# A change to a kernel

A Trainium2 kernel in Tile. Each change is traced through the code before it is run; then its result is given, and at the end why.

## The inputs

From the reference program:

~~~python
D_MODEL = 1024
BATCH = 1
SEQ = 256
DEPTH = 2
N_HEADS = 16
HEAD_DIM = D_MODEL // N_HEADS
CONV_WIDTH = 31
D_FF = ((8 * D_MODEL // 3) + 127) // 128 * 128
N_EXPERTS = 8
TOP_K = 2
Q_BLOCK = 128
EPS = 1e-6
N_A_LAYERS = (DEPTH + 1) // 2
N_B_LAYERS = DEPTH - N_A_LAYERS
N_DENSE = (DEPTH + 1) // 2
N_MOE = DEPTH // 2
FORGET_BIAS_MEAN = 2.0
DEPTH_2 = 1
HEAD_DIM_2 = 64
MIX_WIDTH = D_MODEL
ATT_HEADS = 8
GDN_HEADS = 8
ATT_WIDTH = ATT_HEADS * HEAD_DIM_2
GDN_WIDTH = GDN_HEADS * HEAD_DIM_2
MOBA_BLOCK = 256
MOBA_TOPK = 3
MOBA_QCHUNK = 32
GDN_CHUNK = 64
CONV_WIDTH_2 = 4
D_FF_2 = 4 * D_MODEL
REL_BUCKETS = 32
REL_MAX_EXACT = 16
REL_MAX_DIST = 128
IN_SIZES = [ATT_WIDTH, ATT_WIDTH, ATT_WIDTH, 3 * GDN_WIDTH, GDN_WIDTH, GDN_HEADS, GDN_HEADS]
IN_COLS = sum(IN_SIZES)
_drawn_inputs = setup_inputs
def setup_inputs(seed=0):
    out = dict(first_inputs(seed))
    for name, value in second_inputs(seed + 1).items():
        if name != "x":
            out[name + "_2"] = value
    return out
def setup_inputs(seed=0):
    import zlib
    import numpy as np
    out = dict(_drawn_inputs(seed))
    spreads = {}
    factors = {}
    for name, (base, spread) in spreads.items():
        noise = np.random.default_rng([zlib.crc32(name.encode()), seed]).standard_normal(out[name].shape)
        drawn = base * np.exp(spread * noise) if base else spread * noise
        out[name] = __import__('jax').numpy.asarray(drawn.astype(out[name].dtype))
    for name, factor in factors.items():
        out[name] = (out[name] * factor).astype(out[name].dtype)
    return out
~~~

## The kernel

This version passes the check below. Parts that the changes do not touch are left out, as marked.

~~~python
from contextlib import ExitStack
import concourse.bass as bass
import concourse.tile as tile
from concourse import mybir
from concourse._compat import with_exitstack
F32 = mybir.dt.float32
F32R = mybir.dt.float32r
I32 = mybir.dt.int32
AF = mybir.ActivationFunctionType
ALU = mybir.AluOpType
AX = mybir.AxisListType
P = 128
T = 256
D = 1024
KD = D // P
FF = 2816
FF2 = 4096
NE = 8
NH = 16
NH2 = 8
CW = 31
CPAD = CW
SPAN = CW + 1 - 4 + T
# ... lines 24 to 32 left out
    parts = []
# ... lines 34 to 57 left out
    nmain = pos
# ... lines 59 to 85 left out
_MAIN, _COLS, _LEVEL, _LV, _OH, _SEL = _const_tables()
@with_exitstack
def kernel_body(ctx: ExitStack, tc: tile.TileContext, ins: dict, out: bass.AP):
    nc = tc.nc
    pe, act, dve, pool = nc.tensor, nc.scalar, nc.vector, nc.gpsimd
    cpool = ctx.enter_context(tc.tile_pool(name="consts", bufs=1))
    wpool = ctx.enter_context(tc.tile_pool(name="wstream", bufs=4))
    apool = ctx.enter_context(tc.tile_pool(name="acts", bufs=22))
    kpool = ctx.enter_context(tc.tile_pool(name="work", bufs=2))
    spool = ctx.enter_context(tc.tile_pool(name="small", bufs=2))
    psum = ctx.enter_context(tc.tile_pool(name="psum", bufs=4, space=bass.MemoryType.PSUM))
    dpool = ctx.enter_context(tc.tile_pool(name="scratch", bufs=1, space=bass.MemoryType.DRAM))
    uid = [0]
    def nm(s):
        uid[0] += 1
        return f"{s}_{uid[0]}"
    def b4(s, dt=F32, cols=1024):
        return apool.tile([P, cols], dt, tag="b4", name=nm(s))
    def bank(s, tag="mm"):
        return psum.tile([P, 512], F32, tag=tag, name=nm(s))
    def wk(s, cols, dt=F32, rows=P):
        if cols <= 256:
            return kpool.tile([rows, cols], dt, tag="t1", name=nm(s), bufs=7)
        assert cols <= 518
        return kpool.tile([rows, cols], dt, tag="t2", name=nm(s), bufs=9)
    def sm(s, cols, rows=P, bufs=None):
        return spool.tile([rows, cols], F32, tag=s, name=nm(s), **({"bufs": bufs} if bufs else {}))
    def f(ap):
        return ap.bitcast(F32)
    def v3(t, n):
        return t.rearrange("p (a b) -> p a b", b=n)
    last_pe, last_exp = [None], [None]
    def mm(o, l, r, start, stop):
        last_pe[0] = pe.matmul(o, l, r, start=start, stop=stop, skip_group_check=True).ins
    def transpose(o, src):
        last_pe[0] = pe.transpose(o, src, ident).ins
# ... lines 122 to 125 left out
    def tt(o, a, b, op, eng=None):
        return (eng or dve).tensor_tensor(out=o, in0=a, in1=b, op=op)
    def stt(o, a, s, b, op0, op1, **kw):
        return dve.scalar_tensor_tensor(o, a, s, b, op0=op0, op1=op1, **kw)
    def ts(o, a, s1, s2, op0, op1=None, eng=None):
        if op1 is None:
            return (eng or dve).tensor_scalar(o, a, s1, None, op0=op0)
        return (eng or dve).tensor_scalar(o, a, s1, s2, op0=op0, op1=op1)
    def split(hi, lo, src, eng=None):
        return act.activation(hi, src, AF.Copy), tt(lo, src, f(hi), ALU.subtract, eng)
    nmain = _MAIN.shape[1]
    cm = cpool.tile([P, nmain + _NVEC], F32, name="cm")
    nc.sync.dma_start(cm[:, 0:P], ins["c_main"][:, 0:P])
    xs = []
    for tb in range(2):
# ... lines 141 to 147 stand in the diff
    ident = C("ident")
# ... lines 149 to 156 stand in the diff
    def late(fn):
        if anchor[0] is None:
            return fn()
        with tc.issue_after(anchor[0]):
            return fn()
# ... lines 162 to 166 left out
    def load_rest():
        nc.sync.dma_start(cm[:, P:nmain], ins["c_main"][:, P:])
# ... lines 169 to 176 left out
    RAW_BUFS, HL_BUFS, CV = 4, 6, 1024
    def wraw(ap):
        raw = wpool.tile([P, 2048], F32, tag="raw", name=nm("raw"), bufs=RAW_BUFS)
        nc.sync.dma_start(raw, ap)
        return [raw[:, c:c + CV] for c in range(0, 2048, CV)]
    def wraw_act(ap):
        raw = [b4("raw") for _ in range(2)]
# ... lines 184 to 186 left out
    def wload(ap, n, eng=None, raw=None, act_slots=False):
        raw = raw or wraw(ap)
        H, L = [], []
        for e, r in zip(eng if isinstance(eng, tuple) else (eng, eng), raw):
            if act_slots:
                hi, lo = b4("whi", F32R), b4("wlo", F32R)
            else:
                hi = wpool.tile([P, CV], F32R, tag="whi", name=nm("whi"), bufs=HL_BUFS)
                lo = wpool.tile([P, CV], F32R, tag="wlo", name=nm("wlo"), bufs=HL_BUFS)
            with ExitStack() as order:
                for i in hold:
                    order.enter_context(tc.issue_after(i))
                split(hi, lo, r, e)
            for j in range(0, CV, n):
                H.append(hi[:, j:j + n])
                L.append(lo[:, j:j + n])
        return H, L
    def wcols(w, c, eng=None):
        return wload(w[c], 256, eng)
    def wrows(w, c, eng=None):
        return wload(w[c], D, eng)
    def lin_feat(ps_, W, hT):
        for nb in range(2):
            lin_part(ps_[:, nb * T:(nb + 1) * T], W, hT, nb, range(KD))
# ... lines 211 to 214 left out
    def lin_first(tag, W, hT):
        ps_ = [bank(tag)[:, :T] for _ in range(2)]
        for ks in (range(KD // 2), range(KD // 2, KD)):
            for nb in range(2):
                lin_part(ps_[nb], W, hT, nb, ks)
        return ps_
# ... lines 221 to 226 left out
    def lin_small_mm(w, n, hT, R, scale=1.0):
        raw = wpool.tile([P, 2048], F32, tag="raw", name=nm("raw"), bufs=RAW_BUFS)
        nc.sync.dma_start(raw[:, :D], w)
        hi = wpool.tile([P, CV], F32R, tag="whi", name=nm("whi"), bufs=HL_BUFS)
        lo = wpool.tile([P, CV], F32R, tag="wlo", name=nm("wlo"), bufs=HL_BUFS)
        split(hi, lo, raw[:, :D])
        ps_ = bank("psm")
# ... lines 234 to 237 left out
    def lin_tok(ps_, W, hT, n=256):
        for tb in range(2):
# ... lines 240 to 253 left out
    def rsqrt_mean(ss, tb, scale=1.0 / D):
        vv = sm("var", 1, bufs=4)
        varop[0] = ts(vv, ss, scale, EPS, ALU.mult, ALU.add).ins
        r = sm(f"rstd{tb}", 1)
        anchor[0] = pool.tensor_tensor(out=r, in0=vv, in1=mhalf, op=ALU.pow).ins
        return r
    def square_sum(ss, src):
        j = b4("junk")
        act.activation(j[:, :src.shape[-1]], src, AF.Square, accum_out=ss)
    def hT_tiles(s):
        hi = [b4(s + "hi", F32R) for _ in range(2)]
        lo = [b4(s + "lo", F32R) for _ in range(2)]
        return hi, lo
    def hT_view(hi, lo):
        return ([v3(hi[k // 4], T)[:, k % 4, :] for k in range(KD)],
                [v3(lo[k // 4], T)[:, k % 4, :] for k in range(KD)])
    class Feed:
        def __init__(self, *gains):
            self.gains, self.views, self.wait, self.rs, self.bc = gains, None, [], [None, None], {}
            self.early, self.pre = {}, {}
            self.stats, self.stats_late = [], False
        def piece(self, tb, half, x):
            if self.views is None:
                self.views = [hT_view(*hT_tiles("h")) for _ in self.gains]
            ps_ = bank("tr", "acc")
            for i in range(4):
                transpose(ps_[:, i * P:(i + 1) * P], x[:, half * 512 + i * P:half * 512 + (i + 1) * P])
            self.convert(0, tb, half, ps_)
            self.wait += [(g, tb, half, ps_) for g in range(1, len(self.gains))]
            if half == 1:
# ... lines 284 to 289 stand in the diff
                square_sum(ss[:, tb:tb + 1], x)
            self.set_rs(self.rsqrt2(ss, 1.0 / D))
        def rsqrt2(self, ss, scale):
            vv, r = sm("var2", 2), sm("rstd2", 2)
            varop[0] = ts(vv, ss, scale, EPS, ALU.mult, ALU.add).ins
# ... lines 295 to 298 left out
        def convert(self, g, tb, half, ps_):
            hi, lo = self.views[g]
            o = slice(tb * P, (tb + 1) * P)
            parts = [(half * 4 + i, ps_[:, i * P:(i + 1) * P]) for i in range(4)]
            for k, src in parts:
                h = act.activation(hi[k][:, o], src, AF.Copy, scale=self.gains[g](k))
            for k, src in parts:
                l = stt(lo[k][:, o], src, self.gains[g](k), f(hi[k][:, o]), ALU.mult, ALU.subtract)
            if g == 0 and tb and half:
                hold[:] = [h.ins, l.ins]
        def load(self):
            self.pre, self.early = {key: w() for key, w in self.early.items()}, {}
# ... lines 311 to 336 stand in the diff
            self.wait = []
        def stat(self, tb, x):
            ss = sm("ss", 1, bufs=4)
            square_sum(ss, x)
            self.rs[tb] = rsqrt_mean(ss, tb)
# ... lines 342 to 348 stand in the diff
                act.activation(t, self.bc["ps"][:, :T], AF.Copy, scale=scale)
                self.bc[scale] = t
            return self.bc[scale]
        def R2(self, scale=1.0):
# ... lines 353 to 359 stand in the diff
        def quarter(tb, nh):
            s, c = slice(tb * P, (tb + 1) * P), slice(nh * 512, (nh + 1) * 512)
            for i in range(2):
                mm3(acc[tb][nh], (kt[i][0][:, s], kt[i][1][:, s]), (W[0][i][:, c], W[1][i][:, c]),
                    first and i == 0, i == 1)
        def give_after(q, t):
            with ExitStack() as order:
                if give and taken.get(t):
# ... lines 368 to 381 stand in the diff
        new = [b4("x") for _ in range(2)]
        def take(tb, nh):
            c = slice(nh * 512, (nh + 1) * 512)
            return tt(new[tb][:, c], acc[tb][nh], x[tb][:, c], ALU.add).ins
        return new, (take, lambda tb, nh: nxt.piece(tb, nh, new[tb]))
    def add_normed(acc, g, x, nxt):
        new = [b4("x") for _ in range(2)]
        mg = [b4("mg") for _ in range(2)]
        ss = [sm(f"pss{tb}", 2) for tb in range(2)]
        def take(tb, nh):
            c = slice(nh * 512, (nh + 1) * 512)
            square_sum(ss[tb][:, nh:nh + 1], acc[tb][nh])
            if nh == 0:
                ts(ss[tb][:, 0:1], ss[tb][:, 0:1], 1.0 / D, EPS, ALU.mult, ALU.add)
            else:
                sv, r = sm("psv", 1), sm(f"rstdp{tb}", 1)
                stt(sv, ss[tb][:, 1:2], 1.0 / D, ss[tb][:, 0:1], ALU.mult, ALU.add)
                pool.tensor_tensor(out=r, in0=sv, in1=mhalf, op=ALU.pow)
            tt(mg[tb][:, c], acc[tb][nh], g[:, c], ALU.mult)
            if nh == 0:
                return
            for h in range(2):
                c = slice(h * 512, (h + 1) * 512)
                stt(new[tb][:, c], mg[tb][:, c], r, x[tb][:, c], ALU.mult, ALU.add)
                if not nxt:
                    (nc.sync if h else nc.scalar).dma_start(out[tb * P:(tb + 1) * P, c], new[tb][:, c])
            if nxt and tb:
                for q in ((0, 0), (1, 0), (0, 1), (1, 1)):
                    nxt.piece(*q, new[q[0]])
        return new, (take, None)
    rsel = []
    def row_sel():
        if not rsel:
            rsel.append(cpool.tile([P, 16], F32R, name="rsel"))
# ... lines 416 to 428 left out
        act.activation(e, ab, AF.Exp, scale=-1.0)
# ... lines 430 to 479 left out
    def rows_all(acc, W, hT, done, nxt, ahead=(), begin=0):
# ... lines 481 to 490 left out
    def conv_block(x, feed, nxt):
        hT = feed.views[0]
        w_in = ins["conv_w_in"]
        us = [b4("u", cols=2 * (CPAD + T)) for _ in range(4)]
        uv = []
# ... lines 496 to 500 left out
        cv = [v3(co[c // 4], T)[:, c % 4, :] for c in range(8)]
# ... lines 502 to 505 left out
        def shift(cb, scr, two):
            U = [v3(b4("ush")[:, :2 * SPAN], SPAN) for _ in range(2)] if two else [v3(
                wpool.tile([P, 2048], F32, tag="raw", name=nm("ush"), bufs=RAW_BUFS)[:, :4 * SPAN], SPAN)]
# ... lines 509 to 515 left out
            shifted[cb] = [t[:, g, :] for t in U for g in range(n)]
        def taps_pe(cb):
            pc = bank("pc")
            S, U = v3(diag[cb], 32), shifted[cb]
# ... lines 520 to 522 left out
            return pc[:, :T]
        def project(i):
            return [feed.take(("in", 4 * j + i), lambda: wcols(w_in, 4 * j + i, dve)) for j in range(2)]
        def stationaries(i):
            for cb in (2 * i, 2 * i + 1):
# ... lines 528 to 538 stand in the diff
                shift(cb, scr, i == 2)
            stationaries(i)
        pm = bank("pm", "acc")
        sig = [None]
        def first_taps(cb):
            act.activation(cv[cb], taps_pe(cb), AF.Identity, bias=V("conv_b_dw", cb))
        def mean_part(cb):
# ... lines 546 to 554 stand in the diff
                for cb in range(2):
                    first_taps(cb)
            gate_pair(i, ps_)
        with tc.issue_after(sig[0]):
            act.activation(warm, C("eps"), AF.Silu)
# ... lines 560 to 563 left out
        first_taps(3)
        pst = [[bank("pv", "acc") for _ in range(2)] for _ in range(2)]
        one = C("ones")[:, 0:1]
        def total(w, src, first, last):
            for tb in range(2):
# ... lines 569 to 575 stand in the diff
        pc = taps_pe(4)
        mean_part(2)
        mean_part(3)
        act.activation(m4, pm[:, :T], AF.Copy, scale=-1.0 / 512)
        center(4, pc)
        pc = taps_pe(5)
        for g in range(2):
            c, q = co[0][:, g * 512:(g + 1) * 512], sq[0][:, g * 512:(g + 1) * 512]
            tt(v3(c, T), v3(c, T), m4[:, None, :].to_broadcast([P, 2, T]), ALU.add)
            act.activation(q, c, AF.Square)
            tt(q[:, :T], q[:, :T], q[:, T:], ALU.add)
        center(5, pc)
        ahead = [wload(None, D, dve, raws[0])]
        pc = taps_pe(6)
        for cb in (4, 5):
# ... lines 591 to 603 left out
    def conv_tail(x, cv, pst, ahead, raw, nxt):
# ... lines 605 to 608 left out
        for tb in range(2):
            ts(nmean[:, tb:tb + 1], pst[0][tb][:, 0:1], -1.0 / D, None, ALU.mult)
        tt(msq, nmean, nmean, ALU.mult)
        ts(msq, msq, -EPS, None, ALU.add)
        for tb in range(2):
            varop[0] = stt(var[:, tb:tb + 1], pst[1][tb][:, 0:1], 1.0 / D, msq[:, tb:tb + 1], ALU.mult, ALU.subtract).ins
        anchor[0] = pool.tensor_tensor(out=rr, in0=var, in1=mhalf.to_broadcast([P, 2]), op=ALU.pow).ins
        tt(shift_, nmean, rr, ALU.mult)
        for i, c in enumerate((rr, shift_)):
            for tb in range(2):
                mm(pr[:, i * T + tb * P:i * T + (tb + 1) * P], c[:, tb:tb + 1].to_broadcast([P, P]), ident, True, True)
        hi, lo = hT_tiles("c")
# ... lines 621 to 629 stand in the diff
        bo = bc4("bo", "conv_b_out")
        for tb in range(2):
            t = b4("xb")
            tt(t, x[tb], bo, ALU.add)
            xb.append(t)
        cT = hT_view(hi, lo)
        acc = new_acc()
        new, done = add_residual(acc, xb, nxt)
        with tc.issue_after(anchor[0]):
            rows_all(acc, lambda i: wload(ins["conv_w_out"][i], D, None, raw if i == 1 else None), cT, done, nxt, ahead)
        return new
    def ffn_block(x, feed, nxt):
        hT = feed.views[0]
        wg, wu, wd = ins["ffn_w_gate"], ins["ffn_w_up"], ins["ffn_w_down"]
        acc = new_acc()
        n = FF // 256
        new, done = add_residual(acc, x, nxt)
        pend = None
        def down(c, kt):
            W = wrows(wd, c)
            if nxt and c == n - 1:
                nxt.load()
            if c < n - 1:
                lin_rows(acc, W, kt, c == 0)
# ... lines 654 to 664 stand in the diff
            hi = wk("fhi", 512, F32R)
            lo = wk("flo", 512, F32R)
            split(hi, lo, sg)
            if pend:
                down(*pend)
            pend = (c, [(hi[:, j * T:(j + 1) * T], lo[:, j * T:(j + 1) * T]) for j in range(2)])
        down(*pend)
# ... lines 672 to 698 left out
    def att_values(hp, probs, vtok, ohi, olo):
        po = bank("po", "acc")
        pTs = []
        for j in range(2):
            pt = bank("pt")
# ... lines 704 to 714 left out
    def forget_block(x, feed, nxt):
        hkv, hq = feed.views
        w_kvf = ins["w_kvf"]
        wq = ins["w_q"]
        vt = [b4("v") for _ in range(2)]
        kTt = [b4("kT") for _ in range(2)]
# ... lines 721 to 728 left out
        pend = {}
# ... lines 730 to 742 left out
        def forget_gates(nls):
# ... lines 744 to 748 left out
            act.activation(nlc[:, P:], pc[:, P:384], AF.Copy)
            for r in (slice(32, 64), slice(96, 128)):
                tt(nlc[r, P:], pc[r, P:384], f(nlc[r, P:]), ALU.subtract)
            pool.tensor_copy(nlc[:, 0:P], f(nlc[:, P:T]))
        def add_bias(o, h):
            s = slice(h % 2 * 64, h % 2 * 64 + 64)
            mm(o, row_sel()[s, h:h + 1].to_broadcast([64, P]), nlc[s], True, False)
        def values(hp):
# ... lines 757 to 764 stand in the diff
            lin_feat(ps_, wcols(wq, i), hq)
            tt(v3(half(qTt, i), T), v3(ps_, T), feed.R2(0.125), ALU.mult)
        def v_chunk(i):
            ps_ = bank("pv")
            lin_tok(ps_, wcols(w_kvf, 4 + i), hkv)
            for tb in range(2):
                act.activation(vt[tb][:, i * 256:(i + 1) * 256], ps_[:, tb * 256:(tb + 1) * 256], AF.Copy,
                               scale=feed.rs[tb])
        def scores(hp):
            c = slice(hp % 2 * T, (hp % 2 + 1) * T)
            pend[hp] = att_scores(hp, half(qTt, hp // 2)[:, c], half(kTt, hp // 2)[:, c], add_bias,
# ... lines 776 to 784 left out
        acc = new_acc()
        new, done = add_residual(acc, x, nxt)
        rows_all(acc, lambda i: wrows(ins["w_o"], i), oT, done, nxt)
        return new
    NCH = FF // 256
    moe_gu, moe_d = ins["moe_w_gu"], ins["moe_w_down"]
    class RouteFeed(Feed):
        def __init__(self):
            super().__init__()
            self.rw = sm("rw", KD * NE, bufs=1)
            late(lambda: pool.dma_start(self.rw, ins["router_w"]))
            p0 = nmain + _VPOS["ffn_norm"] + KD
            tt(v3(self.rw, NE), v3(self.rw, NE), cm[:, p0:p0 + KD][:, :, None].to_broadcast([P, KD, NE]), ALU.mult, pool)
            self.xh, self.xl = [], []
# ... lines 799 to 830 stand in the diff
        lg = sm("lg", 16, bufs=1)
        sel = sm("sel", 16, bufs=1)
        m8 = sm("m8", 16, bufs=1)
        for tb in range(2):
            c = slice(tb * NE, (tb + 1) * NE)
            with tc.issue_after(varop[0]):
                stt(lg[:, c], feed.pl[:, c], rs[tb], rbias, ALU.mult, ALU.add)
            dve.max(out=m8[:, c], in_=lg[:, c])
        a = v3(lg, NE)[:, :, None, :].to_broadcast([P, 2, NE, NE])
        b = v3(lg, NE)[:, :, :, None].to_broadcast([P, 2, NE, NE])
        gt_, eq_ = wk("rk_gt", 128), wk("rk_eq", 128)
        g4, e4 = [t.rearrange("p (t a b) -> p t a b", t=2, a=NE) for t in (gt_, eq_)]
# ... lines 843 to 862 left out
        def gather(G, n, hi, lo):
            per = 512 // n
            for b in range(KD // per):
                ps_ = bank("xg")
                parts = [(b * per + i, ps_[:, i * n:(i + 1) * n]) for i in range(per)]
# ... lines 868 to 873 left out
                for k, o in parts:
                    stt(lo[k], o, ffn_gain(k), f(hi[k]), ALU.mult, ALU.subtract)
        def scatter_mat(G, GT, r, ps_):
            for tb in range(2):
                pe.transpose(ps_[:, tb * P:(tb + 1) * P], f(G[tb]), ident)
            for tb in range(2):
                mm(ps_[:, 256:257], f(G[tb]), rs[tb], tb == 0, tb == 1)
            act.activation(GT, ps_[:, :T], AF.Copy)
            act.activation(r, ps_[:, 256:257], AF.Copy)
        def gated(sg, pgu, r):
            act.activation(sg, pgu[:, 0:256], AF.Silu, scale=r)
            stt(sg, pgu[:, 256:512], r, sg, ALU.mult, ALU.mult)
        def scatter(acc, yhi, ylo, GT, gate, bk, after=None):
# ... lines 887 to 902 stand in the diff
            mm(pn[:, 0:NE], C("ones"), sel[:, NE:16], False, True)
            cnt = sm("cnt", NE, bufs=1)
            dve.tensor_copy(cnt, pn[:, 0:NE])
            cmax = sm("cmax", 1, bufs=1)
            dve.tensor_reduce(out=cmax, in_=cnt, axis=AX.X, op=MX)
            cint = spool.tile([P, 1], I32, tag="cint", name="cint", bufs=1)
            dve.tensor_copy(cint, cmax)
            def run():
                most = nc.values_load(cint[0:1, 0:1], min_val=0, max_val=T, skip_runtime_bounds_check_because=
                                      "a count of at most 256 tokens, used in a comparison only")
                with tc.If(most > P):
                    pk = sm("pk", 32, bufs=1)
                    pk3 = v3(pk, 4)
# ... lines 916 to 920 left out
                    g2, xh, xl, wh, wl, mt = [b4("ov", F32R) for _ in range(6)]
                    wr, sg = b4("ovw"), b4("ovs")[:, 0:256]
# ... lines 923 to 930 left out
                    with tc.For_i(0, NE) as ev:
# ... lines 932 to 936 left out
                        def half(w, c, h):
                            if w is moe_gu:
                                src = w[bass.ds(ev, 1)].rearrange("e c h p n -> (e c h) p n")[2 * c + h // 2]
                            else:
                                src = w[bass.ds(ev, 1)].rearrange("e c p n -> (e c) p n")[c]
                            h = h % 2
                            nc.sync.dma_start(wr, src[:, h * 1024:(h + 1) * 1024])
                            split(wh, wl, wr)
                        for c in range(NCH):
# ... lines 946 to 954 left out
                            for j in range(2):
                                half(moe_d, c, j)
                                s = slice(j * P, (j + 1) * P)
                                for nh in range(2):
                                    cc = slice(nh * 512, (nh + 1) * 512)
# ... lines 960 to 964 left out
        def start(e):
            if e % 2 == 0:
                jobs["G"] = one_hots(e)
                hi, lo = [[b4("xg", F32R) for _ in range(2)] for _ in range(2)]
                jobs["pair"] = [[t[k // 4][:, (k % 4) * 256:(k % 4 + 1) * 256] for k in range(KD)] for t in (hi, lo)]
                gather(jobs["G"], 256, *jobs["pair"])
            o = slice((e % 2) * P, (e % 2 + 1) * P)
            J = dict(xg=[[t[:, o] for t in h] for h in jobs["pair"]], r=sm("rse", 1, bufs=3),
                     GT=kpool.tile([P, T], F32R, tag="gt", name=nm("GT"), bufs=2),
                     acc=[bank("acc", "acc") for _ in range(2)])
            scatter_mat([t[:, o] for t in jobs["G"]], J["GT"], J["r"], bank("gt"))
            jobs[e] = J
# ... lines 977 to 996 stand in the diff
        pend = None
        start(0)
        for e in range(NE):
            for c in range(NCH):
                J = jobs[e]
                pgu = bank("pgu")
                for m in range(2):
                    W = feed.take((m, e, c), lambda: wload(moe_gu[e][c][m], 512))
                    for j in range(4):
                        k = 4 * m + j
                        mm3(pgu, (J["xg"][0][k], J["xg"][1][k]), (W[0][j], W[1][j]), k == 0, k == KD - 1)
                    if m == 0 and pend:
# ... lines 1009 to 1015 stand in the diff
                    ov = overflow()
                    nm1, den = sm("nm1", 2, bufs=1), sm("den", 2, bufs=1)
                    ex, gates = sm("ex", 16, bufs=1), sm("gates", 16, bufs=1)
                    for tb in range(2):
                        cc = slice(tb * NE, (tb + 1) * NE)
                        ts(nm1[:, tb:tb + 1], m8[:, tb * NE:tb * NE + 1], -1.0, None, ALU.mult)
                        act.activation(ex[:, cc], lg[:, cc], AF.Exp, bias=nm1[:, tb:tb + 1])
                        stt(gates[:, cc], ex[:, cc], 1.0, sel[:, cc], ALU.mult, ALU.mult, accum_out=den[:, tb:tb + 1])
                    dve.reciprocal(out=den, in_=den)
                    for tb in range(2):
                        cc = slice(tb * NE, (tb + 1) * NE)
                        ts(gates[:, cc], gates[:, cc], den[:, tb:tb + 1], None, ALU.mult)
                if (e, c) == (0, 3):
                    ov()
                if e == NE - 1 and c in (1, 4, 7):
# ... lines 1031 to 1040 stand in the diff
            g12 = sm("g12", KD, bufs=1)
            p1_, p2_ = nmain + _VPOS["final_norm"], nmain + _VPOS["pre_mix_norm_2"]
            tt(g12, cm[:, p1_:p1_ + KD], cm[:, p2_:p2_ + KD], ALU.mult, pool)
            super().__init__(lambda k: g12[:, k:k + 1])
            self.xg, self.stats_late = [b4("xgain") for _ in range(2)], True
        def all_stats(self):
            s1, s2, q = [sm(f"fs{i}", 2) for i in range(3)]
            for tb, x in self.stats:
                square_sum(s1[:, tb:tb + 1], x)
                tt(self.xg[tb], x, gfin[0], ALU.mult)
            self.r1 = self.rsqrt2(s1, 1.0 / D)
            for tb in range(2):
                square_sum(s2[:, tb:tb + 1], self.xg[tb])
# ... lines 1054 to 1062 left out
    def mixer_block(x, feed, nxt):
        hT = feed.views[0]
# ... lines 1065 to 1069 left out
        def chunk(i):
            return feed.take(("w", i), lambda: wcols(w, i, dve))
        qkv = [b4("qkv") for _ in range(3)]
        zs = b4("zs")
        aq, ak, av = b4("aq"), b4("ak"), b4("av")
        def gdn_chunk(i):
# ... lines 1076 to 1081 left out
            for c in range(2):
                cb = 2 * i + c
                o = qkv[i // 2][:, ((i % 2) * 2 + c) * T:((i % 2) * 2 + c + 1) * T]
                ts(o, p3_[:, c, 0:T], V("conv_w_2", cb), None, ALU.mult)
                for j in range(1, 4):
                    stt(o, p3_[:, c, j:j + T], V("conv_w_2", j * 12 + cb), o, ALU.mult, ALU.add)
        def silu(i):
            return act.activation(qkv[i], qkv[i], AF.Silu)
        def gate_chunk(i):
            ps_ = bank("pz")
            lin_feat(ps_, chunk(12 + i), hT)
            z = zs[:, i * 512:(i + 1) * 512]
            tt(v3(z, T), v3(ps_, T), feed.R2(), ALU.mult)
# ... lines 1095 to 1100 stand in the diff
        def qk_out(m, i, ps_):
            tt(v3((aq, ak)[m][:, i * 512:(i + 1) * 512], T), v3(ps_, T), feed.R2(1.0 if m else 0.125), ALU.mult)
        def v_chunk(i):
            ps_ = bank("pav")
            lin_tok(ps_, chunk(4 + i), hT)
            for tb in range(2):
                act.activation(av[:, tb * 512 + i * 256:tb * 512 + (i + 1) * 256], ps_[:, tb * 256:(tb + 1) * 256], AF.Copy,
                               scale=feed.rs[tb])
# ... lines 1109 to 1112 left out
        pend = []
        def att_probs(hp):
            pend.append((hp, att_scores(hp, aq[:, hp * T:(hp + 1) * T], ak[:, hp * T:(hp + 1) * T], None, mask_of)))
        def att_out():
            h_, pr = pend.pop(0)
            o = slice(h_ * T, (h_ + 1) * T)
            att_values(h_, pr, [av[:, 0:512], av[:, 512:1024]], ohi[0][:, o], olo[0][:, o])
        def seq(*steps):
            for s_ in steps:
                with tc.issue_after(last_pe[0]):
                    s_()
        first = [qk_mm(0, 0)]
        seq(lambda: first.append(qk_mm(1, 0)))
# ... lines 1126 to 1132 stand in the diff
        pab = bank("pab")
        for tb in range(2):
            pe.transpose(pab[:, tb * 16:(tb + 1) * 16], abT[:16, tb * P:(tb + 1) * P], ident[0:16, 0:16])
        ya = sm("ya", 16, bufs=1)
        beta = sm("beta", 16, bufs=1)
        pab3 = v3(pab[:, :32], 16)
        tt(v3(ya, 8), pab3[:, :, 0:8], dtb[:, None, :].to_broadcast([P, 2, 8]), ALU.add)
        act.activation(v3(beta, 8), pab3[:, :, 8:16], AF.Sigmoid)
# ... lines 1141 to 1144 left out
        stt(v3(gg, 8), v3(gg, 8), -1.0, ea[:, None, :].to_broadcast([P, 2, 8]), ALU.mult, ALU.mult)
        seq(lambda: gdn_chunk(2), lambda: att_probs(0), lambda: v_chunk(0))
        x = feed.base()
        pg = bank("pgc")
        for tb in range(2):
# ... lines 1150 to 1234 left out
        W, V_, WX = b4("Wi"), b4("Vi"), b4("Wx")
# ... lines 1236 to 1311 left out
        acc = [[bank("acc", "acc") for _ in range(2)], None]
# ... lines 1313 to 1331 left out
        acc[1] = [bank("acc", "acc") for _ in range(2)]
# ... lines 1333 to 1421 left out
    def mlp_block(x, feed, nxt):
        hT = feed.views[0]
        gp = bc4("gpost", "post_mlp_norm_2")
        wu, wd = ins["w_up_2"], ins["w_down_2"]
        acc = new_acc()
        n = FF2 // 256
        new, done = add_normed(acc, gp, x, nxt)
        pend = None
        def down(c, kt):
            W = wrows(wd, c)
            if nxt and c == n - 1:
                nxt.load()
            if c < n - 1:
                lin_rows(acc, W, kt, c == 0)
            else:
                finish(acc, W, kt, False, done)
        for c in range(n):
# ... lines 1439 to 1443 left out
            else:
                pu = bank("pu")
                lin_feat(pu, Wu, hT)
                stt(v3(rl, T), v3(pu, T), 0.0, feed.R2(), MX, ALU.mult)
            tt(rl, rl, rl, ALU.mult, pool)
            hi = wk("fhi", 512, F32R)
            lo = wk("flo", 512, F32R)
            split(hi, lo, rl)
            if pend:
                down(*pend)
            pend = (c, [(hi[:, j * T:(j + 1) * T], lo[:, j * T:(j + 1) * T]) for j in range(2)])
        down(*pend)
        return new
    def feed_of(st):
        fd = {"A": lambda: Feed(gain_of("mix_norm")), "B": lambda: Feed(gain_of("ffn_norm")),
# ... lines 1459 to 1465 stand in the diff
                key = ("d" if m == 2 else m, 0, c)
                if i < MOE_HL:
                    fd.early[key] = lambda ap=ap, n=n: wload(ap, n)
                else:
                    def later(ap=ap, n=n):
                        raw = wraw_act(ap)
                        return lambda: wload(None, n, None, raw)
                    fd.early[key] = later
        else:
            for key, w, c in {"B": (("g", "ffn_w_gate", 0), ("u", "ffn_w_up", 0)), "C": (("k", "w_kvf", 0),),
                              "F": (("w", "w_in_2", 0),), "G": (("u", "w_up_2", 0),)}[st]:
                fd.early[key, c] = lambda w=w, c=c: wload(ins[w][c], 256, None, None, fd.soon)
        fd.soon = st == "G"
        return fd
    blocks = [("A", conv_block), ("B", ffn_block), ("C", forget_block), ("D", moe_block), ("F", mixer_block),
              ("G", mlp_block)]
# ... lines 1482 to 1494 stand in the diff
for _n, _k in _VECS:
    _VPOS[_n] = _NVEC
    _NVEC += _k
_ROWS = ["conv_b_out", "final_norm", "post_mix_norm_2", "post_mlp_norm_2"]
_SMALL = {"b_f": (0, 16), "router_b": (16, 8), "dt_bias_2": (24, 8), "A_log_2": (32, 8)}
def _lay_out(inputs):
    import numpy as np
    g = {k: np.asarray(v) for k, v in inputs.items()}
    def cols(w):
        lead, n = w.shape[:-2], w.shape[-1] // 256
        w = w.reshape(lead + (KD, P, n, 256))
# ... lines 1506 to 1528 left out
    feeds = dict(
# ... lines 1530 to 1532 left out
        conv_w_in=cols(g["conv_w_in"][0]), w_q=cols(g["w_q"][0]), ffn_w_gate=cols(g["ffn_w_gate"][0]),
# ... lines 1534 to 1555 left out
~~~

## The check

Each version is built for the chip and then run in the instruction-level simulator with its race detector on. The run must end, and the outputs must be finite and agree with the reference within bounds. A version can fail by a data race, a semaphore race, a deadlock, NaN or inf, wrong values, a read of memory that it has not written, or a refusal by the build. The simulator fills memory that was never written with NaN and refuses most reads of bytes that still belong to an earlier tile. Tile gives a tile its slot at its first write; tiles of one tag take their slots in the order in which the code first writes them, while other ready work may be reordered; a deadlock over slots is found when the kernel is built.

## Change 1, to the kernel above

~~~diff
--- before.py
+++ after.py
@@ -141,7 +141,7 @@
         t = b4("x")
         nc.sync.dma_start(t, ins["x"][tb * P:(tb + 1) * P, :])
         xs.append(t)
-    nc.sync.dma_start(cm[:, nmain:], ins["vecs"])
+    nc.scalar.dma_start(cm[:, nmain:], ins["vecs"])
     def C(name):
         a, b = _COLS[name]
         return cm[:, a:b]
@@ -149,8 +149,6 @@
     def V(name, i):
         p0 = nmain + _VPOS[name] + i
         return cm[:, p0:p0 + 1]
-    def dw(j, c):
-        return V("conv_w_dw", j * KD + c)
     def bcast_load(t, ap1, n):
         pool.dma_start(t, bass.AP(tensor=ap1.tensor, offset=ap1.offset, ap=[[0, P], [1, n]]))
     anchor, varop, hold = [None], [None], []
@@ -284,6 +282,9 @@
                 self.stats.append((tb, x))
                 if tb and not self.stats_late:
                     self.all_stats()
+        def R_late(self):
+            with tc.issue_after(last_pe[0]):
+                return self.R()
         def all_stats(self):
             ss = sm("ss2", 2)
             for tb, x in self.stats:
@@ -311,26 +312,6 @@
         def take(self, key, make):
             w = self.pre.pop(key, make)
             return w() if callable(w) else w
-        def whole(self, x):
-            ss = [sm("ss", 1, bufs=4) for _ in range(2)]
-            for tb in range(2):
-                square_sum(ss[tb], x[tb])
-            xn = [b4("xn") for _ in range(2)]
-            for tb in range(2):
-                r = rsqrt_mean(ss[tb], tb)
-                ts(xn[tb], x[tb], r, None, ALU.mult)
-            self.views = [hT_view(*hT_tiles("h"))]
-            hi, lo = self.views[0]
-            for k in range(KD):
-                if k % 2 == 0:
-                    ps_ = bank("tr", "acc")
-                o = ps_[:, (k % 2) * T:(k % 2 + 1) * T]
-                for tb in range(2):
-                    pe.transpose(o[:, tb * P:(tb + 1) * P], xn[tb][:, k * P:(k + 1) * P], ident)
-                act.activation(hi[k], o, AF.Copy, scale=self.gains[0](k))
-                if k % 2 == 1:
-                    for j, q in ((k - 1, ps_[:, :T]), (k, o)):
-                        stt(lo[j], q, self.gains[0](j), f(hi[j]), ALU.mult, ALU.subtract)
         def rest(self):
             for w in self.wait:
                 self.convert(*w)
@@ -342,7 +323,7 @@
         def R(self, scale=1.0):
             if scale not in self.bc:
                 if "ps" not in self.bc:
-                    self.bc["ps"] = bank("rb")
+                    self.bc["ps"] = bank("rb", "acc" if self.stats_late else "mm")
                     for tb in range(2):
                         mm(self.bc["ps"][:, tb * P:(tb + 1) * P], self.rs[tb].to_broadcast([P, P]), ident, True, True)
                 t = kpool.tile([P, T], F32, tag="R", name=nm("R"), bufs=2)
@@ -353,7 +334,7 @@
             return self.R(scale)[:, None, :].to_broadcast([P, 2, T])
     def gain_of(name, off=0):
         return lambda k: V(name, off + k)
-    QUARTERS = [(tb, nh) for tb in range(2) for nh in range(2)]
+    QUARTERS = [(tb, nh) for nh in range(2) for tb in range(2)]
     def finish(acc, W, kt, first, done):
         take, give = done
         taken = {}
@@ -368,14 +349,15 @@
                     order.enter_context(tc.issue_after(taken[t]))
                 if give:
                     give(*q)
-        for n, q in enumerate(QUARTERS):
+        for n, q in enumerate(QUARTERS if give else sorted(QUARTERS)):
             with tc.issue_after(last_pe[0]):
                 quarter(*q)
             taken[q] = take(*q)
-            if n == 2:
-                with tc.issue_after(last_pe[0]):
-                    give_after((0, 0), (1, 0))
-        for q in QUARTERS[1:]:
+            if give and n == 2:
+                for g in QUARTERS[:2]:
+                    with tc.issue_after(last_pe[0]):
+                        give_after(g, q)
+        for q in QUARTERS[2:]:
             with tc.issue_after(last_pe[0]):
                 give_after(q, (1, 1))
     def add_residual(acc, x, nxt):
@@ -528,11 +510,16 @@
                 diag[cb] = b4("diag")
                 tt(v3(diag[cb], 32), eye, w4[:, cb * 32:(cb + 1) * 32][:, :, None].to_broadcast([P, 32, 32]), ALU.mult)
         def gate_pair(i, ps_):
+            pas, pgs = ps_[0] if i == 0 else [ps_[0][:, c * T:(c + 1) * T] for c in range(2)], ps_[1]
+            if i == 0:
+                feed.R_late()
             for c in range(2):
                 cb = 2 * i + c
-                sg = kpool.tile([P, T], F32, tag="R", name=nm("sg"), bufs=2)
-                sig[0] = act.activation(sg, ps_[1][:, c * T:(c + 1) * T], AF.Sigmoid, bias=V("conv_b_in", 8 + cb)).ins
-                stt(uv[cb][:, CPAD:], ps_[0][:, c * T:(c + 1) * T], V("conv_b_in", cb), sg, ALU.add, ALU.mult)
+                sg, up = wk("sg", T), wk("up", T)
+                tt(sg, pgs[:, c * T:(c + 1) * T], feed.R(), ALU.mult)
+                sig[0] = act.activation(sg, sg, AF.Sigmoid, bias=V("conv_b_in", 8 + cb)).ins
+                tt(up, pas[c], feed.R(), ALU.mult)
+                stt(uv[cb][:, CPAD:], up, V("conv_b_in", cb), sg, ALU.add, ALU.mult)
             scr = dpool.tile([P, 2 * (CPAD + T)], F32, name=f"uscr{i}")
             pool.dma_start(scr, us[i])
             for cb in (2 * i, 2 * i + 1):
@@ -546,9 +533,13 @@
             mm(pm[:, :T], C("ones"), cv[cb], cb == 0, cb == 3)
         W = project(0)
         for i in range(4):
-            ps_ = [bank("pa"), bank("pg")]
-            for j in range(2):
-                lin_feat(ps_[j], W[j], hT)
+            if i == 0:
+                ps_ = [lin_first("pa", W[0], hT), bank("pg")]
+                lin_feat(ps_[1], W[1], hT)
+            else:
+                ps_ = [bank("pa"), bank("pg")]
+                for j in range(2):
+                    lin_feat(ps_[j], W[j], hT)
             if i < 3:
                 W = project(i + 1)
             if i == 1:
@@ -569,7 +560,7 @@
                 mm(pst[w][tb][:, 0:1], src[:, tb * P:(tb + 1) * P], one, first, last)
         sq = [b4("sq") for _ in range(2)]
         sv = [v3(sq[c // 4], T)[:, c % 4, :] for c in range(8)]
-        m4 = kpool.tile([P, T], F32, tag="R", name=nm("m4"), bufs=2)
+        m4 = wk("m4", T)
         def center(cb, pc):
             stt(cv[cb], pc, V("conv_b_dw", cb), m4, ALU.add, ALU.add)
             return act.activation(sv[cb], cv[cb], AF.Square)
@@ -621,9 +612,11 @@
         for cb in range(8):
             tt(cv[cb], cv[cb], pr[:, :T], ALU.mult)
             tt(cv[cb], cv[cb], pr[:, T:], ALU.add)
-            act.activation(cv[cb], cv[cb], AF.Silu, scale=V("conv_ln_g", cb), bias=V("conv_ln_b", cb))
             o = slice(cb % 4 * T, (cb % 4 + 1) * T)
-            h_, l_ = split(hi[cb // 4][:, o], lo[cb // 4][:, o], cv[cb])
+            sb = dict(scale=V("conv_ln_g", cb), bias=V("conv_ln_b", cb))
+            h_ = act.activation(hi[cb // 4][:, o], cv[cb], AF.Silu, **sb)
+            act.activation(cv[cb], cv[cb], AF.Silu, **sb)
+            l_ = tt(lo[cb // 4][:, o], cv[cb], f(hi[cb // 4][:, o]), ALU.subtract)
             if cb == 3:
                 hold[:] = [h_.ins, l_.ins]
         xb = []
@@ -654,11 +647,21 @@
             else:
                 finish(acc, W, kt, False, done)
         for c in range(n):
-            pg, pu = bank("pg"), bank("pu")
-            lin_feat(pg, feed.take(("g", c), lambda: wcols(wg, c)), hT)
+            sg, su = wk("fsg", 512), wk("fsu", 512)
+            W = feed.take(("g", c), lambda: wcols(wg, c))
+            if c == 0:
+                pgs = lin_first("pg", W, hT)
+            else:
+                pg = bank("pg")
+                lin_feat(pg, W, hT)
+            pu = bank("pu")
             lin_feat(pu, feed.take(("u", c), lambda: wcols(wu, c)), hT)
-            sg, su = wk("fsg", 512), wk("fsu", 512)
-            tt(v3(sg, T), v3(pg, T), feed.R2(), ALU.mult)
+            if c == 0:
+                feed.R_late()
+                for nb in range(2):
+                    tt(sg[:, nb * T:(nb + 1) * T], pgs[nb], feed.R(), ALU.mult)
+            else:
+                tt(v3(sg, T), v3(pg, T), feed.R2(), ALU.mult)
             act.activation(sg, sg, AF.Silu)
             tt(v3(su, T), v3(pu, T), feed.R2(), ALU.mult)
             tt(sg, sg, su, ALU.mult)
@@ -757,8 +760,13 @@
             att_values(hp, pend.pop(hp), vt, oT[0][hp], oT[1][hp])
         half = lambda t, i: t[i // 2][:, (i % 2) * 512:(i % 2 + 1) * 512]
         def k_chunk(i):
+            W = feed.take(("k", i), lambda: wcols(w_kvf, i))
+            if i == 0:
+                for nb, ps_ in enumerate(lin_first("pk", W, hkv)):
+                    tt(half(kTt, i)[:, nb * T:(nb + 1) * T], ps_, feed.R_late(), ALU.mult)
+                return
             ps_ = bank("pk")
-            lin_feat(ps_, feed.take(("k", i), lambda: wcols(w_kvf, i)), hkv)
+            lin_feat(ps_, W, hkv)
             tt(v3(half(kTt, i), T), v3(ps_, T), feed.R2(), ALU.mult)
         def q_chunk(i):
             ps_ = bank("pq")
@@ -799,32 +807,28 @@
             self.pl = None
         def piece(self, tb, half, x):
             if self.pl is None:
-                self.pl, self.xt = bank("pl"), []
+                self.pl, self.xt = bank("pl"), {}
             ps_ = bank("tr", "acc")
             for i in range(4):
-                tr = pe.transpose(ps_[:, i * P:(i + 1) * P], x[:, half * 512 + i * P:half * 512 + (i + 1) * P], ident)
-            last_pe[0] = tr.ins
-            xt = wk("rt", 512)
+                transpose(ps_[:, i * P:(i + 1) * P], x[:, half * 512 + i * P:half * 512 + (i + 1) * P])
+            xt = self.xt[tb, half] = wk("rt", 512)
             act.activation(xt, ps_, AF.Copy)
-            self.xt.append(xt)
+            if half == 0:
+                self.xh.append(b4("xh", F32R))
+                self.xl.append(b4("xl", F32R))
             if half == 1:
                 self.stat(tb, x)
-            else:
-                self.xh.append(b4("xh", F32R))
-                self.xl.append(b4("xl", F32R))
             c = slice(half * 512, (half + 1) * 512)
             split(self.xh[tb][:, c], self.xl[tb][:, c], x[:, c])
-            def logits(j):
+            def logits(t, h):
                 for i in range(4):
-                    k = j % 2 * 4 + i
-                    mm(self.pl[:, j // 2 * NE:(j // 2 + 1) * NE], self.xt[j][:, i * P:(i + 1) * P],
+                    k = h * 4 + i
+                    mm(self.pl[:, t * NE:(t + 1) * NE], self.xt[t, h][:, i * P:(i + 1) * P],
                        self.rw[:, k * NE:(k + 1) * NE], k == 0, k == KD - 1)
-            if (tb, half) == (1, 0):
-                logits(0)
             if (tb, half) == (1, 1):
-                with tc.issue_after(tr.ins):
-                    for j in range(1, 4):
-                        logits(j)
+                with tc.issue_after(last_pe[0]):
+                    for q in sorted(self.xt):
+                        logits(*q)
     def moe_block(x, feed, nxt):
         rs, hhi, hlo = feed.rs, feed.xh, feed.xl
         rbias = bc_small("router_b")
@@ -887,16 +891,18 @@
             for nh in range(2):
                 cc = slice(nh * 512, (nh + 1) * 512)
                 split(yhi[:, cc], ylo[:, cc], acc[nh])
-            for tb in range(2):
-                s = slice(tb * P, (tb + 1) * P)
-                for nh in range(2):
-                    cc = slice(nh * 512, (nh + 1) * 512)
+            for nh in range(2):
+                cc = slice(nh * 512, (nh + 1) * 512)
+                for tb in range(2):
+                    s = slice(tb * P, (tb + 1) * P)
                     ps_ = bk()
                     mm(ps_, GT[:, s], yhi[:, cc], True, False)
                     mm(ps_, GT[:, s], ylo[:, cc], False, True)
-                    stt(x[tb][:, cc], ps_, gate(tb), x[tb][:, cc], ALU.mult, ALU.add)
-                    if after:
-                        after(tb, nh, x[tb])
+                    varop[0] = stt(x[tb][:, cc], ps_, gate(tb), x[tb][:, cc], ALU.mult, ALU.add).ins
+            if after:
+                for q in QUARTERS:
+                    with tc.issue_after(varop[0]):
+                        after(*q, x[q[0]])
         def overflow():
             pn = bank("cnt")
             mm(pn[:, 0:NE], C("ones"), sel[:, 0:NE], True, False)
@@ -977,20 +983,21 @@
         def transposes(p):
             pt = bank("mpt")
             for j in range(2):
-                pe.transpose(pt[:, j * P:(j + 1) * P], p["sg"][:, j * P:(j + 1) * P], ident)
+                transpose(pt[:, j * P:(j + 1) * P], p["sg"][:, j * P:(j + 1) * P])
             p["hi"], p["lo"] = wk("mhi", 256, F32R), wk("mlo", 256, F32R)
             split(p["hi"], p["lo"], pt[:, :256])
-        def down(p):
+        def down(p, nhs=range(2)):
             e, c = p["e"], p["c"]
             J = jobs[e]
-            Wd = feed.take(("d", e, c), lambda: wrows(moe_d[e], c))
-            for nh in range(2):
+            Wd = p.get("W") or feed.take(("d", e, c), lambda: wrows(moe_d[e], c))
+            p["W"] = Wd
+            for nh in nhs:
                 for j in range(2):
                     s = slice(j * P, (j + 1) * P)
                     cc = slice(nh * 512, (nh + 1) * 512)
                     mm3(J["acc"][nh], (p["hi"][:, s], p["lo"][:, s]), (Wd[0][j][:, cc], Wd[1][j][:, cc]),
                         c == 0 and j == 0, c == NCH - 1 and j == 1)
-            if c == NCH - 1:
+            if c == NCH - 1 and 1 in nhs:
                 scatter(J["acc"], b4("yhi", F32R), b4("ylo", F32R), J["GT"],
                         lambda tb: gates[:, tb * NE + e:tb * NE + e + 1], lambda: bank("scat"),
                         nxt.piece if nxt and e == NE - 1 else None)
@@ -1009,7 +1016,11 @@
                         transposes(pend)
                 sg = wk("msg", 256)
                 gated(sg, pgu, J["r"])
-                if pend:
+                if pend and (e, c) == (NE - 1, NCH - 1):
+                    with tc.issue_after(last_pe[0]):
+                        down(pend, (0,))
+                    before = pend
+                elif pend:
                     down(pend)
                 pend = dict(e=e, c=c, sg=sg)
                 if (e, c) == (0, 0):
@@ -1031,10 +1042,14 @@
                     mixer_consts(c // 3)
                 if c == NCH // 2 and e + 1 < NE:
                     start(e + 1)
-        transposes(pend)
+        with tc.issue_after(last_pe[0]):
+            transposes(pend)
+        with tc.issue_after(last_pe[0]):
+            down(before, (1,))
         if nxt:
             nxt.load()
-        down(pend)
+        with tc.issue_after(last_pe[0]):
+            down(pend)
         return x
     class FinalFeed(Feed):
         def __init__(self):
@@ -1095,6 +1110,8 @@
         def qk_chunk(m, i):
             qk_out(m, i, qk_mm(m, i))
         def qk_mm(m, i):
+            if (m, i) == (0, 0):
+                return lin_first("paq", chunk(0), hT)
             ps_ = bank("paq")
             lin_feat(ps_, chunk(2 * m + i), hT)
             return ps_
@@ -1126,7 +1143,8 @@
         feed.all_stats()
         seq(lambda: first.append(lin_small_mm(ins["w_ab_2"], 16, hT, feed.R)), feed.R)
         abT = lin_small_out(*first[2])
-        qk_out(0, 0, first[0])
+        for nb in range(2):
+            tt(aq[:, nb * T:(nb + 1) * T], first[0][nb], feed.R(0.125), ALU.mult)
         qk_out(1, 0, first[1])
         dtb = bc_small("dt_bias_2")
         alog = bc_small("A_log_2")
@@ -1459,7 +1477,13 @@
               "C": lambda: Feed(gain_of("kv_norm"), gain_of("mix_norm", KD)), "D": RouteFeed,
               "F": FinalFeed, "G": lambda: Feed(gain_of("pre_mlp_norm_2"))}[st]()
         if st == "A":
-            fd.early = {("in", 0): lambda: wcols(ins["conv_w_in"], 0)}
+            def halved():
+                raw = wpool.tile([P, 2048], F32, tag="raw", name=nm("raw"), bufs=RAW_BUFS)
+                parts = [raw[:, c:c + CV] for c in range(0, 2048, CV)]
+                for i, t in enumerate(parts):
+                    nc.sync.dma_start(t, ins["conv_w_in"][0][:, i * CV:(i + 1) * CV])
+                return wload(None, 256, None, parts)
+            fd.early = {("in", 0): halved}
         elif st == "D":
             for i, (m, c) in enumerate(MOE_EARLY):
                 ap, n = (moe_d[0][c], D) if m == 2 else (moe_gu[0][c][m], 512)
@@ -1482,13 +1506,15 @@
     x, feed = xs, feed_of("A")
     feed.load()
     load_rest()
-    feed.whole(x)
+    for nh in range(2):
+        for tb in range(2):
+            feed.piece(tb, nh, x[tb])
     for i, (st, fn) in enumerate(blocks):
         nxt = feed_of(blocks[i + 1][0]) if i + 1 < len(blocks) else None
         x = fn(x, feed, nxt)
         feed = nxt
 _VECS = [("mix_norm", 16), ("ffn_norm", 16), ("conv_b_in", 16), ("conv_b_dw", 8), ("conv_ln_g", 8), ("conv_ln_b", 8),
-         ("kv_norm", 8), ("final_norm", 8), ("pre_mix_norm_2", 8), ("pre_mlp_norm_2", 8), ("conv_w_dw", 248), ("conv_w_2", 48),
+         ("kv_norm", 8), ("final_norm", 8), ("pre_mix_norm_2", 8), ("pre_mlp_norm_2", 8), ("conv_w_2", 48),
          ("gdn_norm_w_2", 1)]
 _VPOS = {}
 _NVEC = 0
~~~

### Trace

1. Hunks in order.
- a. The `vecs` DMA moves to `nc.scalar`.
- b. `dw` and the `conv_w_dw` entry of `_VECS` go; `_NVEC` shrinks by 248.
- c. `R_late` is added; `Feed.whole` is removed; `bank("rb")` takes tag "acc" when `stats_late`.
- d. `QUARTERS` becomes nh-major; `finish` is reordered.
- e. `gate_pair` multiplies by `feed.R()`; `sg`, `up`, `m4` move to tag "t1"; trip 0 uses `lin_first` (tag "mm").
- f. `conv_tail` writes `hi` directly by Silu.
- g. `ffn_block`, `k_chunk`, `qk_mm` use `lin_first` on chunk 0.
- h. `RouteFeed.piece`: `xt` is a dict, all logits come last.
- i. `scatter` is nh-major, `after` runs afterwards.
- j. MoE `down` is split by `nhs` at the end.
- k. `halved` loads chunk 0 in two DMAs; stage A is fed by `piece`.

2. Hunks a, b, k-load. A DMA from ACT is HWDGE like one from SP and copies fp32 without a cast, so it is legal. `halved` writes `raw[:, 0:1024]` and `raw[:, 1024:2048]` and passes both parts to `wload`, which splits each. The printed conv code reads taps from `w4`, not `dw`. The `vecs` layout in `_lay_out` is left out.

3. Stage A feed. Does `piece` tolerate the order (0,0), (1,0), (0,1), (1,1)? `convert` writes `hi[k][:, tb*P:]` for k = 0..3 in half 0 and k = 4..7 in half 1; all 16 blocks are written. `stats` gets tb 0 then tb 1, and `if tb and not self.stats_late` fires `all_stats` at (1,1) with both present. Four "tr" banks fill the 4 "acc" slots; with one gain each is released after its own `convert`. `hT` is now x·gain without rstd, and `gate_pair` supplies it: `tt(sg, pgs, feed.R())`, then bias; `tt(up, pas[c], feed.R())`, then bias. The projection is linear per token column, so the value is unchanged. Each `tt` has one PSUM input.

4. "mm" slots in conv trip 0. `lin_first("pa")` first writes pa0, pa1; `lin_feat` writes pg: 3 slots. `R_late` allocates `bank("rb", "mm")`, since `stats_late` is False for A: slot 4. Its two matmuls and the ACT copy into tag "R" need no further "mm" slot. The readers of pa0, pa1, pg then run. Does trip 1 wait on anything cyclic? Its pa, pg are written after rb and wait for releases that depend only on R. At i == 1, `first_taps` adds "pc" banks, freed by an ACT read. Tag "R" in the conv block now holds one tile, because `sg` and `m4` left it; "t1" has 7 slots and `sg`, `up` die within each c.

5. "mm" slots in `ffn_block`, c = 0. `lin_first("pg")` writes two banks, `lin_feat(pu)` a third, `R_late` writes rb as the fourth: 4 of 4. Is an earlier "mm" tile still alive and waiting on R? `pr` of `conv_tail` is last read in the cb loop, before `rows_all`. rb is released after the single scale-1.0 copy. The count is tight but closes. `sg`, `su` are allocated earlier but first written at the same `tt` lines, so slot order in "t2" holds.

6. `k_chunk(0)`: two banks, then rb at nb = 0: 3 slots. At nb = 1 `R_late` returns the cached tile. rb stays alive until `R2(0.125)` in `q_chunk`, because `bc["ps"]` is cached; that leaves 3 slots for pk, pq. The calling order in lines 776 to 784 is left out.

7. Mixer start. paq(0,0) now takes two banks, paq(1,0) one, `psm` one: 4 "mm" tiles, all waiting on R. A fifth "mm" tile for rb would be a cycle. Line `bank("rb", "acc" if self.stats_late else "mm")` closes it, `FinalFeed` setting `stats_late` True. The "acc" slots held four "tr" banks, released after `convert` with one gain. rb's last read is `feed.R(0.125)` just after, long before `acc` tiles. `pab` waits for `psm`, released by `lin_small_out`, whose body is left out. `aq[:, nb*T:(nb+1)*T]` for nb = 0, 1 covers columns 0..511, the old range of `qk_out(0, 0)`.

8. `finish` with `give`. Quarters run (0,0), (1,0), (0,1), (1,1). At n = 2 all four acc banks are written (chunk 0 earlier, or here). `take` of (0,0), (1,0) released two banks. Gives (0,0), (1,0) read only half 0 of `new`, written by those takes, and take the two slots. After n = 3, gives (0,1), (1,1) take the other two; (0,1) statistics read all of `new[0]`, written at n = 0 and 2. For feed C with two gains the four "tr" banks stay until `rest`: 4 of 4, and rb is "mm". Without `give`, `sorted(QUARTERS)` keeps tb-major order, which `add_normed` needs for `ss[tb][:, 0:1]` before nh = 1; the trailing `give_after` does nothing there.

9. `conv_tail`. `h_` reads `cv[cb]` before the in-place Silu (write after read, tracked on the tile); `l_` subtracts `f(hi)` from the fp32 Silu. The output is an SBUF float32r ACT write with `[P,1]` scale and bias pointers.

10. `RouteFeed`. `xh[0]`, `xh[1]` are appended at (0,0), (1,0), before each index is used. `sorted(self.xt)` gives (0,0), (0,1), (1,0), (1,1). The Trainium skill, page "PSUM — Partial Sum Buffer", states that a first matmul clears the written-bits of the whole bank, on the 32-partition quadrants that it writes, but no data, with no error raised on misuse. Group t = 0 runs k = 0..7 in columns 0..7 and is complete before group t = 1 starts in columns 8..15, so no open sum is cut. Four `xt` tiles live in 9 "t2" slots. `pl` holds one "mm" slot.

11. `scatter`. Each (tb, nh) updates its own slice of `x`; `after` runs when all four are written, so statistics see final rows. `after` allocates "tr" in "acc"; expert 7's two banks are released by the splits. "scat" banks rotate, each freed by its `stt`.

12. MoE tail. At (7,10): `down(c=9, (0,))`; then transposes of c = 10, `down(before, (1,))`, `down(c=10)`. Bank nh 0 accumulates c = 9 then 10, bank nh 1 likewise, with no start flag; c = 9 triggers no scatter, c = 10 does. `p["W"]` caches the weights. "whi" use: Wd(9) holds 2 of 6 until `down(before, (1,))`, which precedes `nxt.load()` (2) and Wd(10) (2): 6 of 6, with the gate weights of c = 10 already consumed. "t1" holds `msg`, and hi, lo of c = 9 and 10: 5 of 7. The order edges of `issue_after(last_pe[0])` all point back to earlier PE instructions.

13. Weighing. No printed line yields a race, unwritten read or wrong sum. The riskiest new access is the rb write while four "mm" banks wait on it in the mixer, closed by the "acc" tag line; next is the 4-of-4 count in `ffn_block`. A slot cycle through omitted lines remains the residual risk. The version is forecast to pass.

Verdict before the run: it passes the check (chance of passing: 66 in 100).

### Result

The version passed the check. It also gave the right result on a Trainium2 chip.

## Why change 1 passed

A near version deadlocked:

~~~text
DeadlockException: Deadlock detected!
Tile rb_2673_13091 (needed by I-13092, InstMatmult from kernel.py::119) is waiting for a slot of tag 'mm' of pool 'psum' (bufs=4); all of that tag's slots are held by paq_2649_12926, paq_2650_12927, paq_2651_12976, psm_2672_13066.
Tile whi_2735_13432 (needed by I-13434, InstActivation from kernel.py::135) is waiting for a slot of tag 'whi' of pool 'wstream' (bufs=6); all of that tag's slots are held by whi_2690_13140, whi_2692_13144, whi_2705_13238, whi_2707_13242, whi_2723_13343, whi_2725_13347.
[cut]
~~~

From that version to this one:

~~~diff
--- before.py
+++ after.py
@@ -324,5 +324,5 @@
             if scale not in self.bc:
                 if "ps" not in self.bc:
-                    self.bc["ps"] = bank("rb")
+                    self.bc["ps"] = bank("rb", "acc" if self.stats_late else "mm")
                     for tb in range(2):
                         mm(self.bc["ps"][:, tb * P:(tb + 1) * P], self.rs[tb].to_broadcast([P, P]), ident, True, True)
@@ -1478,5 +1478,11 @@
               "F": FinalFeed, "G": lambda: Feed(gain_of("pre_mlp_norm_2"))}[st]()
         if st == "A":
-            fd.early = {("in", 0): lambda: wcols(ins["conv_w_in"], 0)}
+            def halved():
+                raw = wpool.tile([P, 2048], F32, tag="raw", name=nm("raw"), bufs=RAW_BUFS)
+                parts = [raw[:, c:c + CV] for c in range(0, 2048, CV)]
+                for i, t in enumerate(parts):
+                    nc.sync.dma_start(t, ins["conv_w_in"][0][:, i * CV:(i + 1) * CV])
+                return wload(None, 256, None, parts)
+            fd.early = {("in", 0): halved}
         elif st == "D":
             for i, (m, c) in enumerate(MOE_EARLY):
~~~

The tightest place is tag "mm" of the `psum` pool (`bufs=4`) at the start of `mixer_block`. The change makes `qk_mm(0, 0)` return `lin_first("paq", ...)`, which takes two banks instead of one. `qk_mm(1, 0)` takes a third and `bank("psm")` a fourth. The printed readers of the three `paq` banks multiply by `feed.R(0.125)` or `feed.R2(...)`, and `lin_small_out(*first[2])` is called after `feed.R`. `R` needs the bank `rb`.

The rule, from Tile's slot allocation and the message: a tile gets its slot at its first write and keeps it until its last access, so a fifth tile of a four-slot tag deadlocks when all four holders wait on it. In the near version `bank("rb")` defaulted to "mm". The message shows this: rb_2673_13091, needed by I-13092, waits while paq_2649_12926, paq_2650_12927, paq_2651_12976 and psm_2672_13066 hold the slots. The "whi" wait is likely downstream of the stalled matmuls. The deadlock is found at build, so no program reaches a chip.

`bank("rb", "acc" if self.stats_late else "mm")` keeps it right. `FinalFeed` sets `stats_late` to True, and the four "tr" banks in "acc" are released by `convert`, which does not need `R`. Before the change the plain `bank("rb")` was safe because only three "mm" banks waited on it.

The trace in hindsight. Step 7 decided it: it counted two plus one `paq` banks and `psm`, four "mm" tiles waiting on `R`, and named the "acc" tag line as the closer. The near version's message lists those four holders. One claim of step 8 is false: `add_normed` does not need tb-major order to have `ss[tb][:, 0:1]` written before nh = 1, since the nh-major order (0,0), (1,0), (0,1), (1,1) also takes nh = 0 before nh = 1 for each tb. The claim did not affect the verdict.

Steps 2, 6 and 7 rested partly on left-out lines: the `vecs` layout, the calling order in `forget_block`, and the body of `lin_small_out`. The passing build settles the slot doubts, including the 4-of-4 count in `ffn_block`; the right result on the chip settles the layout doubt for these inputs.

To carry over. When a change splits one PSUM tile into two under a shared tag, count the live tiles of that tag at the point where a later tile that their readers depend on is first written, and compare the count with `bufs`.
